# A change to a kernel

A Trainium2 kernel in raw Bass. Each change is traced through the code before it is run; then its result is given, and at the end why.

## The inputs

From the reference program:

~~~python
D_MODEL = 1024
BATCH = 1
SEQ = 512
DEPTH = 1
DEC_BATCH = 8
DEC_SEQ = 16
PAST_LEN = 512
CHUNK = 64
N_MEM = 256
EPS = 1e-6
GDN_HEADS = 4
GDN_DK = 128
GDN_DV = 128
GDN_CONV = 4
GDN_QK = GDN_HEADS * GDN_DK
GDN_V = GDN_HEADS * GDN_DV
GDN_CONV_DIM = 2 * GDN_QK + GDN_V
SC_DIM = 256
SC_GROUPS = 4
SC_CONV = 3
SB_HEADS = 4
SB_DH = 64
SB_W = SB_HEADS * SB_DH
SB_BLOCK = 128
D_MIX = GDN_V + SC_DIM + SB_W
IN_SIZES = (GDN_QK, GDN_QK, GDN_V, GDN_V, GDN_HEADS, GDN_HEADS,
            SC_DIM, SC_DIM, SC_DIM, SB_W, SB_W, SB_W)
D_IN = 2 * GDN_QK + 2 * GDN_V + 2 * GDN_HEADS + 3 * SC_DIM + 3 * SB_W
MEM_HEADS = 4
MEM_DH = 128
MEM_W = MEM_HEADS * MEM_DH
D_FF = 2816
FFN_CONV = 3
kernel_name = "hybrid_streaming_encoder_step"
F32 = jnp.float32
~~~

The reference program's inputs, by name, type and shape:

~~~text
x_prompt: float32 [1, 512, 1024]
x_sample: float32 [8, 16, 1024]
mem_prompt: float32 [1, 256, 1024]
state_gdn: float32 [1, 8, 4, 128, 128]
cache_gdn_conv: float32 [1, 8, 3, 1536]
cache_sc_conv: float32 [1, 8, 2, 256]
cache_sb_k: float32 [1, 8, 512, 4, 64]
cache_sb_v: float32 [1, 8, 512, 4, 64]
cache_mem_k: float32 [1, 8, 256, 4, 128]
cache_mem_v: float32 [1, 8, 256, 4, 128]
cache_ffn_conv: float32 [1, 8, 2, 2816]
norm_mix_g: float32 [1, 1024]
w_in: float32 [1, 1024, 3592]
gdn_conv_w: float32 [1, 4, 1536]
gdn_A_log: float32 [1, 4]
gdn_dt_bias: float32 [1, 4]
gdn_norm_g: float32 [1, 128]
sc_conv_w: float32 [1, 3, 256]
sc_norm_g: float32 [1, 256]
sb_norm_g: float32 [1, 256]
w_mix_out: float32 [1, 1024, 1024]
norm_mem_g: float32 [1, 1024]
mem_in_norm_g: float32 [1, 1024]
w_mq: float32 [1, 1024, 512]
w_mk: float32 [1, 1024, 512]
w_mv: float32 [1, 1024, 512]
mq_norm_g: float32 [1, 128]
mk_norm_g: float32 [1, 128]
w_mo: float32 [1, 512, 1024]
norm_ffn_g: float32 [1, 1024]
w_gate: float32 [1, 1024, 2816]
w_up: float32 [1, 1024, 2816]
ffn_conv_w: float32 [1, 3, 2816]
w_down: float32 [1, 2816, 1024]
~~~

## The kernel

This version passes the check below. Parts that the changes do not touch are left out, as marked.

~~~python
import concourse.bass as bass
from concourse import mybir
from contextlib import ExitStack
import math
F32 = mybir.dt.float32
F32R = mybir.dt.float32r
ALU = mybir.AluOpType
ACT = mybir.ActivationFunctionType
AX = mybir.AxisListType
P = 128
D_MODEL, SEQ, DEC_BATCH, DEC_SEQ, PAST_LEN = 1024, 512, 8, 16, 512
KD = D_MODEL // P
TOK = SEQ + DEC_BATCH * DEC_SEQ
PT = SEQ // P
NT = TOK // P
HALF = TOK // 2
N_MEM, EPS = 256, 1e-6
# ... lines 18 to 22 left out
FT = D_FF // P
# ... lines 24 to 29 left out
BLK = 2048
# ... lines 31 to 49 left out
R3 = R2 + 6 * BLK * 4
# ... lines 51 to 59 left out
R5 = R3 + FT * TOK * 4
MEMV = R5 + NT * 2048 + 2 * TOK * 4 + HEADS * N_MEM * 4
def hybrid_step(nc, A, O):
    ctx = ExitStack()
    with ctx:
        at_r5 = [R5]
        def at(name, shape, offset, dt=F32):
            return nc.alloc_sbuf_tensor_at(name, shape, dt, offset=offset)
# ... lines 68 to 78 left out
        xres = at("xres", [P, NT, D_MODEL], R0)
# ... lines 80 to 84 left out
        att_m = [at(f"att_m{n}", [P, 648], R0 + 5152 * n + 2560 if n < 3 else MEMV) for n in range(DEEP)]
        att_t = [t[:, 0:640] for t in att_m]
        hhi = at("hhi", [P, KD, TOK], R1, F32R)
        hlo = at("hlo", [P, KD, TOK], R1 + KD * TOK * 4, F32R)
        junk_mk = at("junk_mk", [P, HEADS, P], R3)
        SLOT = (EARLY, EARLY + 4096, EARLY + 8192, MEMV - 4096, RF, RF + 4096,
                R3 + 12 * TOK * 4, R3 + 12 * TOK * 4 + 4096)
# ... lines 92 to 97 left out
        LT = [at(f"LT{n}", [P, HEADS, P], R5 + TILE * n) for n in range(NT)]
        BT = TILE // 2
        XTb = [at(f"XTb{n}", [P, HEADS, BLOCK], R0 + TILE * (1, 1, 3, 3, 5)[n] + BT * (n % 2)) for n in range(NT)]
        Xb = [at(f"Xb{n}", [P, HEADS, BLOCK], MEMV - 4096 + BT * n if n < PT else R0 + TILE * 5 + BT) for n in range(NT)]
        lmb = [at(f"lmb{n}", [P, HEADS, BLOCK], MEMV + BT * n if n < PT else CQ + BT * (n - PT)) for n in range(LM_RING)]
# ... lines 103 to 105 left out
        kmT = [at(f"kmT{n}", [P, HEADS, N_MEM], EARLY + 4096 * n if n < 3 else R5 + 3328 + 4096 * (n - 3) if n < 5
                  else R1 + 4096 * (n - 5)) for n in range(DEC_BATCH)]
        vmask = [at(f"vmask{n}", [P, DEC_BATCH, P], R5 + 4096 * n) for n in range(2)]
# ... lines 109 to 113 left out
        mxhi = at("mxhi", [P, KD, TOK], R3 + 4 * TOK * 4, F32R)
# ... lines 115 to 119 left out
        sqM = [at(f"sqM{n}", [P, TOK], R3 + 30720 + 2560 * n) for n in range(HEADS)]
        qrow = at("qrow", [P, TOK], R3 + 30720 + 2560 * HEADS)
# ... lines 122 to 125 left out
        qkvz = at("qkvz", [P, 16, TOK], R3)
        cq = at("cq", [P, 2, TOK], CQ)
        cq_odd = [at(f"cq_odd{n}", [P, SEQ], o) for n, o in enumerate((R0 + 18016, R3 + 38912))]
        yb = at("yb", [P, 2, TOK], YB)
        kT = at("kT", [P, 2, TOK], KT)
        xT = at("xT", [P, KD, TOK], R3)
        sqx = [at(f"sqx{n}", [P, 2, TOK], EARLY + 5120 * n) for n in range(3)]
        xhi = at("xhi", [P, KD, TOK], R0, F32R)
        xlo = at("xlo", [P, KD, TOK], R3 + KD * TOK * 4, F32R)
        SQX = (0, 1, 2, 1)
        mrow = [at(f"mrow{n}", [P, D_MODEL], CQ + 4096 * n) for n in range(2)]
        rx = at("rx", [P, TOK], YB)
        rcol = at("rcol", [P, NT], YB + TOK * 4)
        qm = at("qm", [P, HEADS, TOK], R3)
        omhi = at("omhi", [P, HEADS, TOK], R3 + 10240, F32R)
# ... lines 141 to 146 stand in the diff
        probT = [at(f"probT{n}", [P, HEADS, 2, P], R3 + 38912 + 4096 * n) for n in range(2)]
        qz = [at(f"qz{n}", [P, HEADS, P], (EARLY + 12288, R5 + 11520)[n]) for n in range(2)]
        oms = at("oms", [P, HEADS, P], R3 + 30720)
        mkout = at("mkout", [P, 2, 512], R3 + 51200)
        pz = [at(f"pz{n}", [P, HEADS, 2, P], RF + 2 * TILE * n) for n in range(2)]
        act = at("act", [P, FT, TOK], R3)
        half_block = KD // 2
        S_HI = [EARLY + 5120 * n for n in range(3)] + [R0 + 14848]
        S_LO = [R5 + 3328 + 5120 * n for n in range(3)]
        shi = [at(f"shi{n}", [P, half_block, HALF], o, F32R) for n, o in enumerate(S_HI)]
        u1, u2, u3 = [at(f"u{n + 1}", [P, HALF], R5 + 3328 + 15360 + HALF * 4 * n) for n in range(3)]
        v1, v2, v3 = [at(f"v{n + 1}", [P, HALF], (RF + 3 * TILE, R0 + 12288, R0 + 13568)[n]) for n in range(3)]
        lead_hi, lead_lo = [at(f"lead_{n}", [P, LEAD, TOK], R0 + LEAD * TOK * 4 * i, F32R) for i, n in enumerate(("hi", "lo"))]
        first_hi, first_lo = [at(f"first_{n}", [P, FIRST, TOK], EARLY + FIRST * TOK * 4 * i, F32R) for i, n in enumerate(("hi", "lo"))]
# ... lines 161 to 163 left out
        w8pad = at("w8pad", [P, KD, 32], MEMV)
        memkT = keep("memkT", [P, HEADS, N_MEM])
        assert at_r5[0] == MEMV
# ... lines 167 to 172 left out
        xn3 = [at(f"xn3{n}", [P, D_MODEL], at_r5[0] - 2 * 2688 - 4096 * (2 - n)) for n in range(2)]
        junk3 = at("junk3", [P, D_MODEL], at_r5[0] - 2 * 2688)
        ident = keep("ident", [P, P])
# ... lines 176 to 189 left out
        xq = {(0, 0): at("xq11", [P, half_block, HALF], RF), (0, 1): at("xq12", [P, half_block, HALF], at_ones),
              (1, 0): at("xq21", [P, half_block, HALF], R3 + 51200), (1, 1): at("xq22", [P, half_block, HALF], R3 + 46080)}
# ... lines 192 to 194 left out
        own8 = keep("own8", [P, DEC_BATCH])
        add4 = keep("add4", [P, 8])
# ... lines 197 to 202 stand in the diff
            return v.rearrange("p (a b) -> p a b", b=dims[-1]) if len(dims) == 2 else v
        w8raw, cacheT, cacheS = lane("w8", KD, 8), lane("cacheT", 12, 24), lane("cacheS", 2, 16)
# ... lines 205 to 225 left out
        flanes = at("flanes", [P, FT * 19], R5)
        fcw = flanes[:, 0:FT * 3].rearrange("p (a b) -> p a b", b=3)
        cacheF = flanes[:, FT * 3:FT * 19].rearrange("p (a b) -> p a b", b=16)
        fcst = at("fcst", [P, FT, 18], R5 + 1696)
        assert at_r5[0] <= 229344, at_r5[0]
        bank = [ctx.enter_context(nc.psum_tensor(f"bank{b}", [P, 512], F32)) for b in range(8)]
        bank_full = [sem(f"bank_full{b}") for b in range(8)]
        bank_free = [sem(f"bank_free{b}") for b in range(8)]
# ... lines 234 to 240 stand in the diff
            *[f"k_cache_loaded{n}" for n in range(DEC_BATCH)], "yb_ready", "apart_zero", "apart_ready", "A_ready", "q_blocks", "past_ready", "st_loaded", "vm_ready", "sqf_ready", "rf_ready", "y_ready",
            "yhi_ready", "ylo_ready", "xres_loaded", "gm_loaded", "f_loaded", "qroot_ready", "qscale_ready",
            "max_ready", "prob_ready", "om_hi", "qz_ready", "ffn_conv", "ffn_silu", "ahi_ready",
            "alo_ready", "out_sb", "out_mk", "out_mv", "out_rows", "out_frows", "out_pstate", "out_sstate",
            "quarters", "s_raw", "s_hi", "s_lo", *[f"t{n}_{k}" for n in ("raw", "hi", "lo") for k in ("gate", "up")],
# ... lines 246 to 248 left out
        def quad(b):
            return bank[b][:, :].rearrange("p (a b) -> p a b", a=4)
# ... lines 251 to 254 left out
        def act_slots(n):
# ... lines 256 to 258 left out
            return (first_hi[:, j, :], first_lo[:, j, :]) if j < FIRST else (hhi[:, j - FIRST, :], hlo[:, j - FIRST, :])
        def last_level(i):
            return LEVELS - 2 if i < PT else SAMPLE_LEVELS - 1
        def half64(g):
            return slice(BLOCK * g, BLOCK * g + BLOCK)
# ... lines 264 to 272 left out
        use = {}
# ... lines 274 to 278 left out
        def filled(eng, key):
            b, n = use[key]
            eng.wait_ge(bank_full[b], n)
            return b
        def evacuated(eng, key):
            b, n = use[key]
            eng.wait_ge(bank_free[b], n)
# ... lines 286 to 291 left out
        def lo_cut(eng, i):
            mine = sum(on_dve(j) == on_dve(i) for j in range(i + 1))
            eng.wait_ge(s["w_lo_dve" if on_dve(i) else "w_lo_ready"], mine)
        def passed(eng, key):
            kind, what = ends[key]
            if kind == "bank":
                filled(eng, what)
            else:
                eng.wait_ge(s["kstep"], what)
# ... lines 301 to 322 left out
        B_MK = [rows(A["w_mk"], k, 4, 0) for k in (0, 4)]
# ... lines 324 to 331 left out
        def wv(t, i):
            _, nk, n = blocks[i]
# ... lines 334 to 357 left out
        def _(pe):
            T = nc.tensor
            def take(key, long=False, at=None):
                at = "long" if long else at or ring[0]
                b = rings[at][ring_at[at] % len(rings[at])]
                ring_at[at] += 1
                turns[b] += 1
                use[key] = (b, turns[b])
                if turns[b] > 1:
                    pe.wait_ge(bank_free[b], turns[b] - 1)
                return b
            def done(ins, key):
                ins.then_inc(bank_full[use[key][0]], 1)
# ... lines 371 to 407 left out
            def unit(name, i, c, h, at="bulk", ks=range(KD)):
# ... lines 409 to 413 left out
                for k in ks:
                    T.matmul(o, wh[:, k, cs], hhi[:, k, hs], start=(k == 0), stop=False)
                    T.matmul(o, wh[:, k, cs], hlo[:, k, hs], start=False, stop=False)
                    ins = T.matmul(o, wl[:, k, cs], hhi[:, k, hs], start=False, stop=(k == KD - 1))
# ... lines 418 to 432 left out
            def down(name, half, blks, left, tiles, ready=None, behind=lambda i: None, cut=lo_cut):
# ... lines 434 to 437 left out
                for i in blks:
                    cut(pe, i)
                    wh, wl = wv(whi, i), wv(wlo, i)
                    for kk in range(blocks[i][1]):
                        if ready:
                            ready(half, k)
                        hi, lo = left(half, k)
                        for t in range(tiles):
                            o = bank[bs[t]][:, :]
                            T.matmul(o, hi[:, t * P:(t + 1) * P], wh[:, kk, :], start=(k == 0), stop=False)
                            T.matmul(o, hi[:, t * P:(t + 1) * P], wl[:, kk, :], start=False, stop=False)
                            ins = T.matmul(o, lo[:, t * P:(t + 1) * P], wh[:, kk, :], start=False, stop=(k == nk - 1))
# ... lines 450 to 457 left out
                    behind(i)
            def rows_tiles(name, half, blks, left, ts):
# ... lines 460 to 462 left out
                for i in blks:
# ... lines 464 to 466 left out
                    for b, t in zip(bs, ts):
                        tt = slice(t * P, (t + 1) * P)
                        for kk in range(blocks[i][1]):
                            hi, lo = left(half, k + kk)
                            T.matmul(bank[b][:, :], hi[:, tt], wh[:, kk, :], start=(k + kk == 0), stop=False)
                            T.matmul(bank[b][:, :], hi[:, tt], wl[:, kk, :], start=False, stop=False)
                            ins = T.matmul(bank[b][:, :], lo[:, tt], wh[:, kk, :], start=False, stop=(k + kk == nk - 1))
# ... lines 474 to 476 left out
                    if ts[-1] == NT - 1:
                        if k < nk:
# ... lines 479 to 492 stand in the diff
                    hp, h2 = divmod(x, 2)
                    b = take(("z", n, 0))
# ... lines 495 to 501 left out
                for b2 in range(2):
                    bt = 2 * x + b2
                    pe.wait_ge(s[f"k_cache_loaded{bt}"], 16)
                    for hp in range(2):
                        g = 2 * b2 + hp
                        r = slice(32 * g, 32 * g + 32)
# ... lines 508 to 513 left out
            def turn_probs(n):
# ... lines 515 to 517 left out
                lo = 640 - nb * P
                for g in range((nb + 3) // 4):
                    b = take(("AT", n, g))
                    for j in range(4 * g, min(nb, 4 * g + 4)):
                        ins = T.transpose(bank[b][:, (j % 4) * P:(j % 4 + 1) * P],
                                          att_a[n % DEEP][:, lo + j * P:lo + (j + 1) * P], ident[:, :])
# ... lines 524 to 599 left out
            across(("cq", 0), B_CQ, hhi, hlo, ready=lambda c, k: pe.wait_ge(s["hlo_ready"], k + 1) if c == 0 else None)
            ring[0], ring_at["main"] = "main", 2
            pe.wait_ge(s["w8_ready"], 1)
            pe.wait_ge(s["hf_ready"], KD)
# ... lines 604 to 823 left out
            for i in range(PT):
                tt = slice(i * P, (i + 1) * P)
# ... lines 826 to 874 left out
            down("out", 0, B_OUT[0], left_y, NT, ready_y)
            ring[0] = "tail"
# ... lines 877 to 884 stand in the diff
                wh, wl = wv(whi, blks[part]), wv(wlo, blks[part])
                for kk in range(4):
                    k = 4 * part + kk
                    for t in range(2):
                        o, tt = bank[bs[t]][:, :], slice(t * P, (t + 1) * P)
                        T.matmul(o, mhi[:, k, tt], wh[:, kk, :], start=(k == 0), stop=False)
                        T.matmul(o, mhi[:, k, tt], wl[:, kk, :], start=False, stop=False)
                        ins = T.matmul(o, mlo[:, k, tt], wh[:, kk, :], start=False, stop=(k == KD - 1))
                        if k == KD - 1:
                            done(ins, (name, 0, t))
                    if kk < 3:
                        behind(kk)
                if part == 0:
                    step(ins, blks[0])
                else:
# ... lines 900 to 910 stand in the diff
                evacuated(pe, ("mk", 0, t))
                b = take(("memkT", t))
                for h in range(HEADS):
                    ins = T.transpose(bank[b][:, h * P:(h + 1) * P], mkout[:, t, h * P:(h + 1) * P], ident[:, :])
                done(ins, ("memkT", t))
            across(("mq", 1), B_MQ[1], hhi, hlo, cs=(1,))
            mv_banks = [take(("mv", 0, t)) for t in range(2)]
            def query_sums(kk):
                if kk == 1:
# ... lines 920 to 928 left out
            def query_columns():
# ... lines 930 to 932 left out
                for t in range(NT):
                    ins = T.matmul(bank[b][:, HEADS * t:HEADS * t + HEADS], qrow[:, t * P:(t + 1) * P],
                                   ident[:, :].rearrange("p (g r) -> p g r", r=32)[:, :, 0], start=True, stop=True)
                done(ins, ("mqc", 0))
            memory_rows("mv", B_MV, 0, mv_banks, behind=query_sums)
# ... lines 938 to 948 left out
            def mem_probs(i):
                pe.wait_ge(s["prob_ready"], i + 1)
                for g in range(2):
                    b = take(("pT", i, g))
                    for j in range(4):
                        h, nb = 2 * g + j // 2, j % 2
                        ins = T.transpose(bank[b][:, j * P:(j + 1) * P], probs[i % 2][:, h, nb * P:(nb + 1) * P],
                                          ident[:, :])
# ... lines 957 to 969 left out
            def sample_scores():
                pe.wait_ge(s["qz_ready"], 3)
                for g in range(2):
                    b = take(("ms", PT, g))
                    for j in range(2):
                        h = 2 * g + j
                        for b2 in range(2):
                            for p in range(DEC_BATCH // 2):
                                bt, r = 2 * p + b2, slice(32 * p, 32 * p + 32)
# ... lines 979 to 983 left out
            def sample_values():
# ... lines 985 to 987 left out
                for h in range(HEADS):
                    for nb in range(2):
                        for b2 in range(2):
                            for p in range(DEC_BATCH // 2):
                                bt, r = 2 * p + b2, slice(32 * p, 32 * p + 32)
# ... lines 993 to 997 left out
            def turn_sample_values():
                evacuated(pe, ("oms", 0))
                b = take(("om", PT))
                for h in range(HEADS):
                    ins = T.transpose(bank[b][:, h * P:(h + 1) * P], oms[:, h, :], ident[:, :])
                done(ins, ("om", PT))
            def mem_out(n, *halves):
# ... lines 1005 to 1012 stand in the diff
            mem_scores(1)
            memory_rows("mv", B_MV, 1, mv_banks)
            for i in range(NT):
# ... lines 1016 to 1020 left out
                    mem_values(i - 1)
                mem_probs(i)
# ... lines 1023 to 1045 stand in the diff
                i, name = gu_block(kind, j), (kind, j)
                lo_cut(pe, i)
                wh, wl = wv(whi, i), wv(wlo, i)
# ... lines 1049 to 1059 left out
                def x_part(c, k):
                    return quarter(hhi, c, k), quarter(hlo, c, k)
# ... lines 1062 to 1072 left out
                use[name, 1, 1] = use[name, 1, 0] if kind == "up" else use[name, "p5"]
                ends[i] = ("bank", (name, 1, 0))
            for j in range(1, FT // 2):
                for kind in ("gate", "up"):
                    if j in SEVEN[kind]:
                        seven(kind, j)
                    else:
                        across((kind, j), gu_block(kind, j), hhi, hlo)
# ... lines 1081 to 1087 left out
        def _(sp):
# ... lines 1089 to 1102 left out
            D(mrow[0][:, :], A["mem_prompt"][0:P, :]).then_inc(s["mrow_loaded"], 16)
            D(mrow[1][:, :], A["mem_prompt"][P:2 * P, :]).then_inc(s["mrow_loaded"], 16)
# ... lines 1105 to 1158 left out
            D(memT[:, :, :], A["memT"]).then_inc(s["memT_loaded"], 16)
# ... lines 1160 to 1166 left out
            for i in range(B_MK[0], B_MO[0][0] + 1):
                load_w(i)
                if i == B_MQ[1]:
                    D(gffn[:, :], A["norm_ffn_g"].partition_broadcast(P)).then_inc(s["gm_loaded"], 16)
# ... lines 1171 to 1208 left out
            for half in range(2):
                for t in range(NT):
                    evacuated(sp, ("dn", half, t))
                    c = slice(512 * half, 512 * half + 512)
                    dst = O["y_prompt"][t * P:(t + 1) * P, c] if t < PT else O["y_sample"][:, c]
                    D(dst, xres[:, t, c]).then_inc(s["out_y"], 16)
# ... lines 1215 to 1218 left out
        def _(pool):
# ... lines 1220 to 1240 left out
            G.tensor_tensor(add4[:, :], add4[:, :], ident[:, 96:104], ALU.add).then_inc(s["add4_ready"], 1)
            pool.wait_ge(s["small_loaded"], 16)
            G.tensor_copy(w8pad[:, :, 0:8], w8raw[:, :, :]).then_inc(s["w8_ready"], 1)
            pool.wait_ge(s["hhi_ready"], KD)
# ... lines 1245 to 1247 left out
            pool.wait_ge(s["mk_rstd"], 1)
# ... lines 1249 to 1314 left out
            def beta_source(i):
                if i >= 2:
                    filled(pool, ("brow", i - 2))
                G.tensor_tensor(rsrc[i % 2][1][:, :, :], spread(ident[:, :], 1, [P, HEADS, P]),
# ... lines 1319 to 1324 left out
            for i in range(NT):
# ... lines 1326 to 1329 left out
                G.tensor_tensor(XTb[i][:, :, :], spread(bident[:, :], 1, [P, HEADS, BLOCK]), XTb[i][:, :, :], ALU.subtract)\
# ... lines 1331 to 1352 left out
            for n, f in enumerate(GN):
# ... lines 1354 to 1356 left out
                G.tensor_tensor(mxlo[:, f, :], mixed(f), mxhi[:, f, :].bitcast(F32), ALU.subtract)\
                    .then_inc(s["ylo_ready"], 1)
            passed(pool, B_MV[1])
# ... lines 1360 to 1368 stand in the diff
            def weight_sums(kind, j):
                i, t = gu_block(kind, j), traw[kind]
# ... lines 1371 to 1373 left out
                G.tensor_tensor(t[:, 0], corner(w, 0, 1), corner(w, 0, 0), ALU.subtract)
                G.tensor_tensor(corner(w, 0, 1), corner(w, 1, 1), corner(w, 0, 1), ALU.subtract).then_inc(s["traw_" + kind], 1)
                pool.wait_ge(s["traw_" + kind], 2 * seventh(kind, j) - 1)
                link(G.tensor_tensor(t[:, 1], corner(w, 1, 1), t[:, 0], ALU.subtract))
                G.tensor_tensor(t[:, 2], corner(w, 1, 0), t[:, 1], ALU.subtract).then_inc(s["traw_" + kind], 1)
# ... lines 1379 to 1383 left out
        def _(act_e):
# ... lines 1385 to 1402 left out
                    e.wait_ge(s["traw_" + kind], 2 * seventh(kind, j))
                    V(thi[kind][:, :, :, :], traw[kind][:, :, :, :], ACT.Copy).then_inc(s["thi_" + kind], 1)
# ... lines 1405 to 1414 stand in the diff
            e.wait_ge(s["gains_loaded"], 16)
            def token_hi(p):
# ... lines 1417 to 1435 left out
            for h in range(2):
                b = filled(e, ("rx", h))
                ins = V(rx[:, h * HALF:(h + 1) * HALF], bank[b][:, 0:HALF], ACT.Ln, bias=epsc[:, :], scale=1.0 / D_MODEL)
# ... lines 1439 to 1441 left out
            for k in range(KD):
                e.wait_ge(s["hf_ready"], k + 1)
                V(hhi[:, k, :], xT[:, k, :], ACT.Copy).then_inc(s["hhi_ready"], 1)
# ... lines 1445 to 1451 left out
            e.wait_ge(s["mrow_loaded"], 32)
# ... lines 1453 to 1455 left out
            rstd(0, 2, sem="mk_rstd")
# ... lines 1457 to 1497 left out
            def to_sbuf_half(dst, key, h):
                b = filled(e, key)
                V(dst[:, h * HALF:(h + 1) * HALF], bank[b][:, 0:HALF], ACT.Copy).then_inc(bank_free[b], 1)
# ... lines 1501 to 1525 left out
            def samples_to_yc():
                b = filled(e, ("oc", 2))
                for h2 in range(2):
                    r = slice(64 * h2, 64 * h2 + 64)
                    for hp in range(2):
                        src = bank[b][r, :].rearrange("p (b a q t) -> p b a q t", b=DEC_BATCH, a=2, q=2)[:, :, hp, h2, :]
# ... lines 1532 to 1606 left out
            for i in range(NT):
# ... lines 1608 to 1620 left out
                V(scr[6 + i % 2][:, :, :], quad(b), ACT.Exp).then_inc(bank_free[b], 1)
# ... lines 1622 to 1650 left out
            def w_part(i):
                b = filled(e, ("wT", i))
                if i < PT:
                    ins = V(scr[6 + i % 2][:, :, :], quad(b), ACT.Copy, scale=-1.0)
                else:
                    for n in range(2):
                        ins = V(apart(apart_w[:, n, :, :], n), apart(quad(b), n), ACT.Copy, scale=-1.0)
                ins.then_inc(bank_free[b], 1)
            def vn_part(i):
                b = filled(e, ("vn", i))
                V((smp_vn if i == PT else scr[8 + i % 2])[:, :, :], quad(b), ACT.Copy).then_inc(bank_free[b], 1)
            def o_part(i):
                b = filled(e, ("o", i) if i < PT else ("oT", 0))
                V(qkvz[:, 0:HEADS, i * P:(i + 1) * P], quad(b), ACT.Copy).then_inc(bank_free[b], 1)
# ... lines 1665 to 1679 left out
            for i in range(PT):
# ... lines 1681 to 1687 left out
                elif i == 1:
                    b = filled(e, ("o", PT))
                    V(smp_o[:, :, :], quad(b), ACT.Copy).then_inc(bank_free[b], 1)
# ... lines 1691 to 1701 left out
            def square_rows(n, base, name, junk):
                for half in range(2):
                    evacuated(e, (name, half, n))
# ... lines 1705 to 1711 stand in the diff
                ins = V(mhi[:, k, :], memT[:, k, :], ACT.Copy, scale=gains[:, 1, k:k + 1])
            ins.then_inc(s["mem_hi"], 1)
            for n in range(NT):
                if n == PT:
                    cut_hi(B_MK[0])
# ... lines 1717 to 1723 stand in the diff
            for t in range(2):
                b = filled(e, ("mk", 0, t))
# ... lines 1726 to 1729 left out
                rstd(17 + 4 * t, HEADS, DK, sem="mk_rstd")
# ... lines 1731 to 1739 left out
            for t in range(2):
                b = filled(e, ("memkT", t))
                V(memkT[:, :, t * P:(t + 1) * P], quad(b), ACT.Copy).then_inc(bank_free[b], 1)
# ... lines 1743 to 1768 left out
            def om_part(i):
                b = filled(e, ("om", i))
                V(omhi[:, :, i * P:(i + 1) * P], quad(b), ACT.Copy).then_inc(s["om_hi"], 1)
            def sample_probs_turned():
                e.wait_ge(s["pz_ready"], 1)
                for g in range(2):
                    b = filled(e, ("pT", PT, g))
                    for n in range(2):
                        ins = V(apart(pz[n][:, 2 * g:2 * g + 2, :, :].rearrange("p h n t -> p (h n) t"), n), apart(quad(b), n), ACT.Copy)
# ... lines 1778 to 1780 left out
            for i in range(NT):
# ... lines 1782 to 1790 left out
                    cut_hi(B_MO[1][0])
                if i >= 3:
# ... lines 1793 to 1808 stand in the diff
                if n >= LEAD + FIRST + KD:
                    passed(e, ("dn",) + divmod(n - FIRST - KD, FT))
# ... lines 1811 to 1830 left out
            for j in range(FT // 2):
# ... lines 1832 to 1838 left out
                for c in range(2):
# ... lines 1840 to 1845 left out
                    if ct == 0:
                        for c0 in range(2):
                            conv_half(c0, (("gate", 0), c0, 0), 0)
                        norm_hi("norm3", 4)
# ... lines 1850 to 1881 left out
        def _(dve):
# ... lines 1883 to 1888 left out
            def cut_lo(i):
# ... lines 1890 to 1892 left out
                dve.wait_ge(s["w_hi_ready"], i + 1)
                V.tensor_tensor(wv(wlo, i), wv(wraw, i), wv(whi, i).bitcast(F32), ALU.subtract)\
# ... lines 1895 to 1908 stand in the diff
            def hidden_lo(k):
                dve.wait_ge(s["hhi_ready"], k + 1)
                V.tensor_tensor(hlo[:, k, :], xT[:, k, :], hhi[:, k, :].bitcast(F32), ALU.subtract).then_inc(s["hlo_ready"], 1)
            def token_lo(k):
                dve.wait_ge(s["xhi_ready"], k + 1)
                V.scalar_tensor_tensor(out=xlo[:, k, :], in0=xT[:, k, :], scalar=gains[:, 0, k:k + 1],
                                       in1=xhi[:, k, :].bitcast(F32), op0=ALU.mult, op1=ALU.subtract).then_inc(s["xlo_ready"], 1)
# ... lines 1916 to 1927 left out
            V.tensor_tensor(wlo[0][:, 0:first], wraw[0][:, 0:first], whi[0][:, 0:first].bitcast(F32), ALU.subtract)\
# ... lines 1929 to 1933 left out
            V.tensor_tensor(wlo[0][:, first:BLK], wraw[0][:, first:BLK], whi[0][:, first:BLK].bitcast(F32), ALU.subtract)\
# ... lines 1935 to 1960 left out
            for h2 in range(2):
                r = slice(64 * h2, 64 * h2 + 64)
# ... lines 1963 to 2114 left out
            for i in range(NT):
# ... lines 2116 to 2123 left out
                V.tensor_tensor(qkD[i][:, :, :], quad(b), d, ALU.mult).then_inc(bank_free[b], 1)
                b = filled(dve, ("kk", i))
                V.tensor_tensor(LT[i][:, :, :], quad(b), d, ALU.mult).then_inc(bank_free[b], 1)
# ... lines 2127 to 2130 left out
                V.tensor_tensor(LT[i][:, :, :], LT[i][:, :, :], quad(b), ALU.mult).then_inc(bank_free[b], 1)
# ... lines 2132 to 2151 left out
            for n, (l, i) in enumerate(LM_ORDER):
# ... lines 2153 to 2159 left out
                if l < last_level(i):
                    V.tensor_tensor(XTb[i][:, :, :], XTb[i][:, :, :], packed(b), ALU.subtract).then_inc(bank_free[b], 1)
# ... lines 2162 to 2202 left out
            for i in range(PT):
                b = filled(dve, ("dS", i))
                if i == 0:
                    V.tensor_copy(stP[0][:, :, :], quad(b)).then_inc(bank_free[b], 1)
# ... lines 2207 to 2233 left out
            def add_res(name, half, t):
                b = filled(dve, (name, half, t))
                c = slice(512 * half, 512 * half + 512)
                V.tensor_tensor(xres[:, t, c], xres[:, t, c], bank[b][:, :], ALU.add).then_inc(bank_free[b], 1)
# ... lines 2238 to 2250 stand in the diff
                if n == 2:
                    cut_lo(B_OUT[1][1])
            dve.wait_ge(s["gm_loaded"], 16)
            dve.wait_ge(s["mem_hi"], 1)
            for k in range(KD):
                ins = V.scalar_tensor_tensor(out=mlo[:, k, :], in0=memT[:, k, :], scalar=gains[:, 1, k:k + 1],
                                             in1=mhi[:, k, :].bitcast(F32), op0=ALU.mult, op1=ALU.subtract)
            ins.then_inc(s["mem_lo"], 1)
            for n in range(NT):
                if n == PT:
                    cut_lo(B_MK[0])
                add_res("out", 1, n)
                if n == PT:
                    cut_lo(B_MK[1])
                scaled_rows("norm2", n, 7, gmem, xn2)
                if n >= 1:
                    norm_lo("norm2", n - 1)
            norm_lo("norm2", PT)
            cut_lo(B_MQ[0])
            for n in range(2):
                ins = V.memset(qz[n][:, :, :], 0.0)
            ins.then_inc(s["qz_ready"], 1)
            cut_lo(B_MQ[1])
            for t in range(2):
                dve.wait_ge(s["mk_rstd"], 2 + t)
                c = slice(17 + 4 * t, 21 + 4 * t)
                link(V.tensor_scalar(stat[:, 1, c], stat[:, 2, c], stat[:, 2, t:t + 1], None, ALU.mult))
                b = filled(dve, ("mk", 0, t))
# ... lines 2279 to 2299 left out
            def om_part(i):
                dve.wait_ge(s["om_hi"], i + 1)
                b, _ = use[("om", i)]
                c = slice(i * P, (i + 1) * P)
                V.tensor_tensor(omlo[:, :, c], quad(b), omhi[:, :, c].bitcast(F32), ALU.subtract).then_inc(bank_free[b], 1)
# ... lines 2305 to 2320 left out
            for i in range(NT):
# ... lines 2322 to 2340 left out
                if i >= 3:
                    scaled_rows("norm3", i - 3, 12, gffn, xn3)
                if i == 3:
                    cut_lo(B_GU[0][0])
            norm_lo("norm3", 0)
            om_part(PT)
            scaled_rows("norm3", 2, 12, gffn, xn3)
            add_mem(3)
            norm_lo("norm3", 1)
            scaled_rows("norm3", 3, 12, gffn, xn3)
            norm_lo("norm3", 2)
            add_mem(4)
            dve.wait_ge(s["f_loaded"], 16)
            scaled_rows("norm3", 4, 12, gffn, xn3)
# ... lines 2355 to 2358 left out
            norm_lo("norm3", 3)
            norm_lo("norm3", 4)
            def act_lo(n):
                half, k = divmod(n, FT)
                dve.wait_ge(s["ahi_ready"], n + 1)
                hi, lo = act_slots(n)
                V.tensor_tensor(lo, act[:, k, :], hi.bitcast(F32), ALU.subtract).then_inc(s["alo_ready"], 1)
# ... lines 2366 to 2374 stand in the diff
                dve.wait_ge(s["quarters"], 2)
                raw = [t[:, :, :] for t in sraw]
                link(V.tensor_tensor(raw[0], x(1, 0), x(1, 1), ALU.add))
                V.tensor_tensor(raw[2], x(0, 0), x(1, 0), ALU.subtract)
                link(V.tensor_tensor(raw[1], raw[0], x(0, 0), ALU.subtract))
                V.tensor_tensor(raw[3], x(0, 1), raw[1], ALU.subtract).then_inc(s["s_raw"], 4)
            def token_sums_lo():
                for n in range(4):
                    dve.wait_ge(s["s_hi"], n + 1)
                    V.tensor_tensor(slo[n][:, :, :], sraw[n][:, :, :], shi[n][:, :, :].bitcast(F32), ALU.subtract)\
                        .then_inc(s["s_lo"], 1)
            def weight_sums(kind, j):
# ... lines 2387 to 2392 left out
                V.tensor_tensor(t[:, 0], corner(w, 0, 1), corner(w, 0, 0), ALU.subtract)
                V.tensor_tensor(corner(w, 0, 1), corner(w, 1, 1), corner(w, 0, 1), ALU.subtract).then_inc(s["traw_" + kind], 1)
                dve.wait_ge(s["traw_" + kind], 2 * seventh(kind, j) - 1)
                link(V.tensor_tensor(t[:, 1], corner(w, 1, 1), t[:, 0], ALU.subtract))
                V.tensor_tensor(t[:, 2], corner(w, 1, 0), t[:, 1], ALU.subtract).then_inc(s["traw_" + kind], 1)
            def weight_sums_lo(kind, j):
                dve.wait_ge(s["thi_" + kind], seventh(kind, j))
                V.tensor_tensor(tlo[kind][:, :, :, :], traw[kind][:, :, :, :], thi[kind][:, :, :, :].bitcast(F32), ALU.subtract)\
                    .then_inc(s["tlo_" + kind], 1)
            def times(ct, h, other):
                hs = slice(h * HALF, (h + 1) * HALF)
# ... lines 2404 to 2541 left out
def kernel(**inputs):
# ... lines 2543 to 2549 left out
    for name, a in given.items():
        arrays[f"in_{name}"] = _np.ascontiguousarray(a)
        A[name] = nc.dram_tensor(f"in_{name}", a.shape, F32, kind="ExternalInput").ap()
    for name, shape, _ in _OUTS:
        O[name] = nc.dram_tensor(f"out_{name}", shape, F32, kind="ExternalOutput").ap()
# ... lines 2555 to 2562 left out
~~~

## The check

Each version is built for the chip and then run in the instruction-level simulator with its race detector on. The run must end, and the outputs must be finite and agree with the reference within bounds. A version can fail by a data race, a semaphore race, a deadlock, NaN or inf, wrong values, a read of memory that it has not written, or a refusal by the build. The simulator fills memory that was never written with NaN and refuses most reads of bytes that still belong to an earlier tile. The race detector takes semaphore waits and drains, with what follows from them, as order. Queue order serves between TensorE's matmuls and transposes, except in the row-tile case below; on another engine it does not order a compute instruction's write after an earlier compute instruction's read, whatever the distance. It also counts as data races, when nothing orders them, two engines on one PSUM bank and 32-partition quadrant, reads included; two matmuls from different row tiles of one tiling mode into one bank and quadrant; and two Pool instructions in which different Q7 cores both read or both write the same 16 partitions, the cores being counted from each operand's start partition. A wait on an engine's compute instruction covers its earlier compute instructions. Most reads of SBUF or PSUM bytes last written under another tensor's name are refused, padding included.

## Change 1, to the kernel above

~~~diff
--- before.py
+++ after.py
@@ -141,6 +141,10 @@
         omlo = at("omlo", [P, HEADS, TOK], R3 + 20480, F32R)
         gmem = at("gmem", [P, D_MODEL], R3 + 30720)
         xn2 = [at(f"xn2{n}", [P, D_MODEL], R3 + 34816 + 4096 * n) for n in range(2)]
+        tn2 = [at(f"tn2{n}", [P, D_MODEL], R3 + 4096 * n) for n in range(2)]
+        tn3 = [at(f"tn3{n}", [P, D_MODEL], R3 + 4096 * n) for n in range(2)]
+        hraw2 = [at(f"hraw2{n}", [P, D_MODEL], MEMV - 4096 + 4096 * n) for n in range(2)]
+        hraw3 = [at(f"hraw3{n}", [P, D_MODEL], R5 + 3328 + 4096 * n) for n in range(2)]
         junk2 = at("junk2", [P, D_MODEL], R3 + 43008)
         gffn = at("gffn", [P, D_MODEL], R3 + 47104)
         probs = [at(f"probs{n}", [P, HEADS, N_MEM], R3 + 30720 + 4096 * n) for n in range(2)]
@@ -197,6 +201,13 @@
         lanes = keep("lanes", [P, LANES])
         epsc = keep("epsc", [P, 1])
         nA = keep("nA", [P, HEADS])
+        NORMS = {"norm2": (tn2, hraw2, 0), "norm3": (tn3, hraw3, NT)}
+        QT = P // 4
+        TURNS = 4 * 16
+        def by_token(t):
+            return t[:, :].rearrange("p (a k t) -> p k a t", a=4, k=KD)
+        def by_feature(t, n):
+            return t[:, :, n * P:(n + 1) * P].rearrange("p k (a t) -> p k a t", a=4)
         def lane(name, *dims):
             c, n = LANE_AT[name]
             v = lanes[:, c:c + n]
@@ -234,7 +245,7 @@
         w_loaded = [sem(f"w_loaded{n}") for n in range(3)]
         s = {n: sem(n) for n in (
             "eps_ready", "ident_ready", "consts", "small_loaded", "gains_loaded", "w_first", "w_first_lo", *[f"x_loaded{n}" for n in range(X_PARTS)], "ones_ready", "xhi_ready", "xlo_ready", "sqx_ready", "sqs_ready", "rx_ready",
-            "hf_ready", "hhi_ready", "hlo_ready", "mrow_loaded", "memT_loaded", "mem_hi", "mem_lo", "mk_rstd", "pz_ready", "rstd_ready", "xn_ready", "h_hi_ready",
+            "hf_ready", "hhi_ready", "hlo_ready", "mrow_loaded", "memT_loaded", "mem_hi", "mem_lo", "mk_rstd", "pz_ready", "rstd_ready", "xn_ready", "tn_ready", "rows_turned", "h_hi_ready", "h_lo_ready",
             "w_hi_ready", "w_lo_ready", "w_lo_dve", "w8_ready", "add4_ready", "kstep", "conv_done", "cq_zeros", "sig_ready", "silu_done", "sq_ready",
             "l2_ready", "ratio_act", "ratio_ready", "decay_row", "decay_src", "beta_src", "gates", "gates_act", "dif_ready", "dt_ready", "dtu_ready", "small_exp",
             "lt_ready", "xt0_ready", "xb_ready", "xt_zero", "lb_ready", "lm_ready", "kd_ready", *[f"v_cache_loaded{n}" for n in range(DEC_BATCH)],
@@ -479,14 +490,6 @@
                             step(ins, i)
                         else:
                             ends[i] = ("bank", (name, half, NT - 1))
-            def turn_rows(kind, n, src, ready):
-                pe.wait_ge(s["xn_ready"], ready)
-                for g in range(2):
-                    b = take((kind, n, g))
-                    for j in range(4):
-                        ins = T.transpose(bank[b][:, j * P:(j + 1) * P], src[:, (4 * g + j) * P:(4 * g + j + 1) * P],
-                                          ident[:, :])
-                    done(ins, (kind, n, g))
             def scores(n):
                 kind, x, i = SB_ITEMS[n]
                 if kind == "p":
@@ -877,8 +880,6 @@
             rows_tiles("out", 1, B_OUT[1], left_y, (0, 1))
             for n in range(2, NT):
                 rows_tiles("out", 1, B_OUT[1], left_y, (n,))
-                for t in ((0, 1) if n == 2 else (n - 1,)):
-                    turn_rows("norm2", t, xn2[t % 2], t + 1)
             pe.wait_ge(s["mem_lo"], 1)
             def memory_rows(name, blks, part, bs, behind=lambda kk: None):
                 lo_cut(pe, blks[part])
@@ -900,11 +901,8 @@
                     ends[blks[1]] = ("bank", (name, 0, 1))
             mk_banks = [take(("mk", 0, t)) for t in range(2)]
             memory_rows("mk", B_MK, 0, mk_banks)
-            memory_rows("mk", B_MK, 1, mk_banks,
-                        behind=lambda kk: turn_rows("norm2", PT, xn2[PT % 2], NT) if kk == 0 else None)
-            for n in range(NT):
-                for g in range(2):
-                    evacuated(pe, ("norm2", n, g))
+            memory_rows("mk", B_MK, 1, mk_banks)
+            pe.wait_ge(s["h_lo_ready"], NT)
             across(("mq", 0), B_MQ[0], hhi, hlo)
             across(("mq", 1), B_MQ[1], hhi, hlo, cs=(0,))
             for t in range(2):
@@ -1005,8 +1003,6 @@
                 evacuated(pe, ("om", n))
                 for half in halves or range(2):
                     rows_tiles("mo", half, B_MO[half], lambda h, k: (omhi[:, k, :], omlo[:, k, :]), (n,))
-            def turn_norm3(n):
-                turn_rows("norm3", n, xn3[n % 2], NT + n + 1)
             ring[0] = "all"
             ring_at["all"] = mv_banks[1] + 1
             mem_scores(0)
@@ -1023,23 +1019,13 @@
                 if i >= 2:
                     mem_out(i - 2)
             sample_values()
-            turn_norm3(0)
+            mem_out(3)
             turn_sample_values()
-            mem_out(3)
-            turn_norm3(1)
-            mem_out(PT, 0)
-            turn_norm3(2)
-            mem_out(PT, 1)
-            turn_norm3(3)
-            for n in range(3):
-                for g in range(2):
-                    evacuated(pe, ("norm3", n, g))
+            mem_out(PT)
+            pe.wait_ge(s["h_lo_ready"], NT + 3)
             across_half(("gate", 0), B_GU[0][0], 0)
-            turn_norm3(4)
             across_half(("up", 0), B_GU[0][1], 0)
-            for n in range(3, NT):
-                for g in range(2):
-                    evacuated(pe, ("norm3", n, g))
+            pe.wait_ge(s["h_lo_ready"], NT + NT)
             across_half(("gate", 0), B_GU[0][0], 1)
             across_half(("up", 0), B_GU[0][1], 1)
             def seven(kind, j):
@@ -1360,9 +1346,7 @@
             for n in range(2):
                 ins = G.memset(pz[n][:, :, :, :], 0.0)
             ins.then_inc(s["pz_ready"], 1)
-            for n in range(3):
-                for g in range(2):
-                    evacuated(pool, ("norm3", n, g))
+            pool.wait_ge(s["h_lo_ready"], NT + 3)
             for k in range(2):
                 G.tensor_tensor(xq[0, k][:, :, :], quarter(hhi, 0, k).bitcast(F32), quarter(hlo, 0, k).bitcast(F32), ALU.add)\
                     .then_inc(s["quarters"], 1)
@@ -1405,10 +1389,13 @@
             def rstd(col, n=1, width=D_MODEL, sem="rstd_ready"):
                 link(V(stat[:, 1, col:col + n], stat[:, 0, col:col + n], ACT.Ln, bias=epsc[:, :], scale=1.0 / width))
                 V(stat[:, 2, col:col + n], stat[:, 1, col:col + n], ACT.Exp, scale=-0.5).then_inc(s[sem], 1)
-            def hi_part(kind, n, dst):
-                for g in range(2):
-                    b = filled(e, (kind, n, g))
-                    V(dst[:, 4 * g:4 * g + 4], quad(b), ACT.Copy).then_inc(s["h_hi_ready"], 1)
+            def turn_rows(kind, n):
+                src, dst, at = NORMS[kind]
+                e.wait_ge(s["tn_ready"], at + n + 1)
+                for a in range(4):
+                    nc.scalar.dma_start(dst[n % 2][:, 256 * a:256 * a + 256].rearrange("(b r) c -> b r c", b=4),
+                                        src[n % 2][QT * a:QT * a + QT, :].rearrange("r (b c) -> b r c", b=4))\
+                        .then_inc(s["rows_turned"], 16)
             LN_EXP = "natural_log_exp_and_others"
             e.preload_act_table_set(LN_EXP)
             e.wait_ge(s["eps_ready"], 1)
@@ -1705,7 +1692,9 @@
                 link(V(junk[:, :], xres[:, n, :], ACT.Square, accum_out=stat[:, 0, base + n:base + n + 1]))
                 rstd(base + n)
             def norm_hi(kind, n):
-                hi_part(kind, n, hhi[:, :, n * P:(n + 1) * P])
+                _, raw, at = NORMS[kind]
+                e.wait_ge(s["rows_turned"], TURNS * (at + n + 1))
+                V(by_feature(hhi, n), by_token(raw[n % 2]), ACT.Copy).then_inc(s["h_hi_ready"], 1)
             cut_hi(B_OUT[1][1])
             e.wait_ge(s["memT_loaded"], 16)
             for k in range(KD):
@@ -1717,7 +1706,11 @@
                     cut_hi(B_MK[1])
                 square_rows(n, 7, "out", junk2)
                 if n >= 1:
-                    norm_hi("norm2", n - 1)
+                    turn_rows("norm2", n - 1)
+                if n >= 2:
+                    norm_hi("norm2", n - 2)
+            turn_rows("norm2", PT)
+            norm_hi("norm2", PT - 1)
             norm_hi("norm2", PT)
             cut_hi(B_MQ[0])
             cut_hi(B_MQ[1])
@@ -1793,16 +1786,22 @@
                     square_rows(i - 3, 12, "mo", junk3)
                 if i == 3:
                     cut_hi(B_GU[0][0])
+                if i == PT:
+                    turn_rows("norm3", 0)
             square_rows(2, 12, "mo", junk3)
             b = filled(e, ("oms", 0))
             V(oms[:, :, :], quad(b), ACT.Copy).then_inc(bank_free[b], 1)
+            turn_rows("norm3", 1)
             norm_hi("norm3", 0)
             om_part(PT)
+            turn_rows("norm3", 2)
             norm_hi("norm3", 1)
             square_rows(3, 12, "mo", junk3)
             norm_hi("norm3", 2)
+            turn_rows("norm3", 3)
             square_rows(4, 12, "mo", junk3)
             cut_hi(27)
+            turn_rows("norm3", 4)
             norm_hi("norm3", 3)
             def act_hi(n):
                 half, k = divmod(n, FT)
@@ -1895,14 +1894,6 @@
                     .then_inc(s["w_lo_dve"], 1)
             for t in cb:
                 V.memset(t[:, 0:PAD], 0.0)
-            def lo_part(kind, n, hi, lo):
-                for g in range(2):
-                    lo_part.count += 1
-                    dve.wait_ge(s["h_hi_ready"], lo_part.count)
-                    b, _ = use[(kind, n, g)]
-                    V.tensor_tensor(lo[:, 4 * g:4 * g + 4], quad(b), hi[:, 4 * g:4 * g + 4].bitcast(F32), ALU.subtract)\
-                        .then_inc(bank_free[b], 1)
-            lo_part.count = 0
             def hidden(k):
                 V.scalar_tensor_tensor(out=xT[:, k, :], in0=xT[:, k, :], scalar=gains[:, 0, k:k + 1], in1=rx[:, :],
                                        op0=ALU.mult, op1=ALU.mult).then_inc(s["hf_ready"], 1)
@@ -2238,13 +2229,18 @@
             def scaled_rows(kind, n, base, g, xn):
                 evacuated(dve, ({"norm2": "out", "norm3": "mo"}[kind], 1, n))
                 dve.wait_ge(s["rstd_ready"], {"norm2": 1, "norm3": 1 + NT}[kind] + n)
-                if n >= 2:
-                    filled(dve, (kind, n - 2, 1))
                 V.scalar_tensor_tensor(out=xn[n % 2][:, :], in0=xres[:, n, :], scalar=stat[:, 2, base + n:base + n + 1],
                                        in1=g[:, :], op0=ALU.mult, op1=ALU.mult).then_inc(s["xn_ready"], 1)
+                tn, _, at = NORMS[kind]
+                dve.wait_ge(s["xn_ready"], at + n + 1)
+                if n >= 2:
+                    dve.wait_ge(s["rows_turned"], TURNS * (at + n - 1))
+                V.transpose(tn[n % 2][:, :], xn[n % 2][:, :].rearrange("p (k b c) -> p b k c", k=KD, b=4)).then_inc(s["tn_ready"], 1)
             def norm_lo(kind, n):
-                c = slice(n * P, (n + 1) * P)
-                lo_part(kind, n, hhi[:, :, c], hlo[:, :, c])
+                _, raw, at = NORMS[kind]
+                dve.wait_ge(s["h_hi_ready"], at + n + 1)
+                V.tensor_tensor(by_feature(hlo, n), by_token(raw[n % 2]), by_feature(hhi, n).bitcast(F32), ALU.subtract)\
+                    .then_inc(s["h_lo_ready"], 1)
             dve.wait_ge(s["xres_loaded"], 32)
             for n in range(NT):
                 add_res("out", 0, n)
@@ -2366,9 +2362,7 @@
             def token_sums():
                 def x(c, k):
                     return xq[c, k][:, :, :]
-                for n in range(NT):
-                    for g in range(2):
-                        evacuated(dve, ("norm3", n, g))
+                dve.wait_ge(s["h_lo_ready"], NT + NT)
                 for k in range(2):
                     ins = V.tensor_tensor(x(1, k), quarter(hhi, 1, k).bitcast(F32), quarter(hlo, 1, k).bitcast(F32), ALU.add)
                 link(ins)
~~~

### Trace

1. The diff, hunk by hunk.
- Buffers: `tn2`/`tn3` at R3 and R3+4096, `hraw2` at MEMV-4096 and MEMV, `hraw3` at R5+3328 and R5+7424, each [P, 1024] fp32.
- Constants: `NORMS`, `QT` = 32, `TURNS` = 64, and the views `by_token` and `by_feature`.
- Semaphores `tn_ready`, `rows_turned`, `h_lo_ready` are added.
- PE: `turn_rows` and every call of it go. The `norm2`/`norm3` bank waits become waits on `h_lo_ready` (5, 8, 10). `mem_out` is reordered.
- Pool: the `norm3` bank waits become `h_lo_ready` >= 8.
- ACT: `hi_part` goes. `turn_rows` issues four DMAs per tile, and `norm_hi` reads `hraw` instead of PSUM. In the norm2 loop, `norm_hi` moves from n-1 to n-2.
- ACT, norm3: `turn_rows` calls are interleaved.
- DVE: `lo_part` goes. `scaled_rows` gains a 32x32-block transpose, `norm_lo` reads `hraw`, and `token_sums` waits `h_lo_ready` >= 10.

2. Is the index arithmetic of the new transpose right? The input view "p (k b c) -> p b k c" puts block m = 8b+k at columns 32m. The Trainium skill's VectorE page says a DVE transpose gives independent 32x32 blocks. So tn[32a+c, 256b+32k+t] = xn[32a+t, 128k+32b+c].
The DMA for quarter a gives hraw[32b+r, 256a+c] = tn[32a+r, 256b+c]. With c = 32k+t that is xn[32a+t, 128k+32b+r], which is feature 32b+r of block k and token 32a+t.
`by_token` reads column (a k t) as [k, a, t], and `by_feature` puts it at token 32a+t of tile n. The values agree with a full transpose.

3. Are the DMA patterns legal? The source view "r (b c) -> b r c" has dim 0 stepping 256 elements and dim 1 stepping partitions. The destination "(b r) c -> b r c" steps 32 partitions in dim 0 and one in dim 1. The Trainium skill's DMA page says a non-leading dim that steps whole partitions builds and runs but lands in the wrong bytes on the chip. Whether the simulator addresses it flatly is not printed. This stays an open hazard, possible but not settled by the lines.

4. Counts. `tn_ready` reaches n+1 per norm2 tile and 5+n+1 for norm3, since `at` is 0 and then NT = 5. `xn_ready` has the same count, so `dve.wait_ge(s["xn_ready"], at + n + 1)` is met by the instruction before it. `rows_turned` gains 4*16 = 64 per tile, which agrees with `TURNS`. `h_hi_ready` and `h_lo_ready` now gain one per tile instead of two, and every printed wait uses the new count.

5. The norm2 handshake between ACT and DVE, run by hand. ACT:
- n=0: `square_rows(0, ...)`.
- n=1: `square_rows(1, ...)`, `turn_rows("norm2", 0)`. The test `if n >= 2` is false, so there is no `norm_hi`.
- n=2: `square_rows(2, ...)`, `turn_rows("norm2", 1)`, `norm_hi("norm2", 0)`.

So the first increment of `h_hi_ready` comes after `square_rows(2, 7, "out", junk2)` on ACT.

DVE, whose loop the diff leaves as it was:
- n=0: `add_res("out", 1, 0)`, `scaled_rows("norm2", 0, ...)`.
- n=1: `add_res("out", 1, 1)`, `scaled_rows("norm2", 1, ...)`, then `if n >= 1: norm_lo("norm2", n - 1)`, which is `norm_lo("norm2", 0)`.
- n=2: `add_res("out", 1, 2)`, and so on.

What does `norm_lo("norm2", 0)` need? Its line is `dve.wait_ge(s["h_hi_ready"], at + n + 1)`, which is >= 1. What does `square_rows(2)` need? `for half in range(2): evacuated(e, (name, half, n))` waits for the bank of ("out", 1, 2) to be freed.

6. Who frees that bank? `add_res` does, with `.then_inc(bank_free[b], 1)`, and for ("out", 1, 2) this is DVE's n=2 trip, after `norm_lo("norm2", 0)`. Could an earlier increment meet the wait? `evacuated` waits for the use's own turn number, and `take` lets turn n of a bank begin only after turn n-1 was freed. The count of turn n therefore comes only from that use's own evacuation.
Could `scaled_rows` at n=1 stall first? It needs `rstd_ready` 1+1 = 2, which ACT's n=1 `square_rows` gives. With n < 2 there is no `rows_turned` wait. DVE does arrive at `norm_lo(0)`.

7. The cycle is closed. ACT stands in `square_rows(2)` for `add_res("out", 1, 2)`. DVE stands in `norm_lo("norm2", 0)` for `h_hi_ready` >= 1. That increment is in `norm_hi("norm2", 0)`, behind ACT's wait in program order. Nothing else increments `h_hi_ready`: `hi_part`, the old producer, is removed.
In the old code `norm_hi("norm2", 0)` ran in ACT's n=1 trip, before `square_rows(2)`, so the old pairing was consistent. Moving ACT back by one trip without moving DVE makes the cycle. It depends on no timing.

8. Does PE change this? `rows_tiles("out", 1, ..., (2,))` can fill its bank without either engine, but filling is not freeing. Later, `pe.wait_ge(s["h_lo_ready"], NT)` would starve as well.

9. Is `rows_turned` itself sound? At n=2 ACT would issue turn 1's DMAs before waiting for 64 in `norm_hi(0)`. `turn_rows(1)` needs only `tn_ready` >= 2, which DVE reaches without any `rows_turned` wait. Were the loop to get there, turn 0's and turn 1's DMAs could share the semaphore in flight. The same page warns that such a wait can pass before the earlier DMA has landed. ACT is stuck before turn 1 is issued, so this overlap is not met first.

10. norm3 on DVE: the printed order is `scaled_rows(2)`, `add_mem(3)`, `norm_lo(1)`, `scaled_rows(3)`. ACT's `norm_hi(1)` comes before `square_rows(3)` there, so no like cycle shows in those lines. Some lines around it are left out.

11. Weighing. The mutual wait of step 7 occurs on every schedule, at norm2's third tile. The shared `rows_turned` lies behind it. The patterns of step 3 come one trip earlier, in `turn_rows("norm2", 0)`, or at build, but whether the simulator or builder objects is not shown. The forecast is a deadlock between ACT in `square_rows(2, 7, "out", junk2)` and DVE in `norm_lo("norm2", 0)`.

Verdict before the run: it deadlocks (chance of passing: 3 in 100).

### Result

The version was refused by the build.

~~~text
AssertionError: Cannot rearrange SBTensorHandle or PSumTensorHandle across different partitions
  line 2549, in kernel: hybrid_step(nc, A, O)
  line 1367, in hybrid_step: @block.scalar
  line 1709, in _: turn_rows("norm2", n - 1)
  line 1396, in turn_rows: nc.scalar.dma_start(dst[n % 2][:, 256 * a:256 * a + 256].rearrange("(b r) c -> b r c", b=4),
~~~

## Trying a fix

Step 3 left the pattern open: line 1396's `"(b r) c -> b r c"` splits `hraw2`'s partitions, and the build refuses it. The repair needs plain 32-partition slices, sixteen per tile. Behind it wait step 7's cycle and step 9's shared `rows_turned`, in norm3 too; both are mended here.

~~~diff
--- before.py
+++ after.py
@@ -204,5 +204,7 @@
         NORMS = {"norm2": (tn2, hraw2, 0), "norm3": (tn3, hraw3, NT)}
         QT = P // 4
-        TURNS = 4 * 16
+        TURNS = 16 * 16
+        def rows_landed(eng, m):
+            eng.wait_ge(s[f"rows_turned{m % 2}"], TURNS * (m // 2 + 1))
         def by_token(t):
             return t[:, :].rearrange("p (a k t) -> p k a t", a=4, k=KD)
@@ -246,5 +248,5 @@
         s = {n: sem(n) for n in (
             "eps_ready", "ident_ready", "consts", "small_loaded", "gains_loaded", "w_first", "w_first_lo", *[f"x_loaded{n}" for n in range(X_PARTS)], "ones_ready", "xhi_ready", "xlo_ready", "sqx_ready", "sqs_ready", "rx_ready",
-            "hf_ready", "hhi_ready", "hlo_ready", "mrow_loaded", "memT_loaded", "mem_hi", "mem_lo", "mk_rstd", "pz_ready", "rstd_ready", "xn_ready", "tn_ready", "rows_turned", "h_hi_ready", "h_lo_ready",
+            "hf_ready", "hhi_ready", "hlo_ready", "mrow_loaded", "memT_loaded", "mem_hi", "mem_lo", "mk_rstd", "pz_ready", "rstd_ready", "xn_ready", "tn_ready", "rows_turned0", "rows_turned1", "h_hi_ready", "h_lo_ready",
             "w_hi_ready", "w_lo_ready", "w_lo_dve", "w8_ready", "add4_ready", "kstep", "conv_done", "cq_zeros", "sig_ready", "silu_done", "sq_ready",
             "l2_ready", "ratio_act", "ratio_ready", "decay_row", "decay_src", "beta_src", "gates", "gates_act", "dif_ready", "dt_ready", "dtu_ready", "small_exp",
@@ -1394,7 +1396,8 @@
                 e.wait_ge(s["tn_ready"], at + n + 1)
                 for a in range(4):
-                    nc.scalar.dma_start(dst[n % 2][:, 256 * a:256 * a + 256].rearrange("(b r) c -> b r c", b=4),
-                                        src[n % 2][QT * a:QT * a + QT, :].rearrange("r (b c) -> b r c", b=4))\
-                        .then_inc(s["rows_turned"], 16)
+                    for b in range(4):
+                        nc.scalar.dma_start(dst[n % 2][QT * b:QT * b + QT, 256 * a:256 * a + 256],
+                                            src[n % 2][QT * a:QT * a + QT, 256 * b:256 * b + 256])\
+                            .then_inc(s[f"rows_turned{(at + n) % 2}"], 16)
             LN_EXP = "natural_log_exp_and_others"
             e.preload_act_table_set(LN_EXP)
@@ -1694,5 +1697,5 @@
             def norm_hi(kind, n):
                 _, raw, at = NORMS[kind]
-                e.wait_ge(s["rows_turned"], TURNS * (at + n + 1))
+                rows_landed(e, at + n)
                 V(by_feature(hhi, n), by_token(raw[n % 2]), ACT.Copy).then_inc(s["h_hi_ready"], 1)
             cut_hi(B_OUT[1][1])
@@ -2235,5 +2238,5 @@
                 dve.wait_ge(s["xn_ready"], at + n + 1)
                 if n >= 2:
-                    dve.wait_ge(s["rows_turned"], TURNS * (at + n - 1))
+                    rows_landed(dve, at + n - 2)
                 V.transpose(tn[n % 2][:, :], xn[n % 2][:, :].rearrange("p (k b c) -> p b k c", k=KD, b=4)).then_inc(s["tn_ready"], 1)
             def norm_lo(kind, n):
@@ -2259,7 +2262,8 @@
                 if n == PT:
                     cut_lo(B_MK[1])
+                if n >= 2:
+                    norm_lo("norm2", n - 2)
                 scaled_rows("norm2", n, 7, gmem, xn2)
-                if n >= 1:
-                    norm_lo("norm2", n - 1)
+            norm_lo("norm2", PT - 1)
             norm_lo("norm2", PT)
             cut_lo(B_MQ[0])
~~~

Sliced DMAs need no partition rearrange; each tile counts 256. Alternating semaphores let a turn's increments begin only after the same parity's previous wait. DVE now reaches `norm_lo(n - 2)` after `add_res(n)`, so ACT can pass `square_rows(n)`, and before `tn_ready` permits `hraw` reuse. Risks: one more semaphore, the unbuilt `V.transpose` with a four-dimensional input and flat output, and `tn3` over `qm` or other left-out buffers. These keep the chance moderate. Chance of passing: 57 in 100.

The patched version passed the check.

The run confirms that the version with plain 32-partition slices builds, ends and agrees within bounds; it was not run on a chip. The patch cures the fault. The later `norm_lo` and the split semaphore were not tested alone. It gives up DVE's `norm_lo` one tile behind, now two in norm2. Moving ACT's `norm_hi` back to n-1 was another place to break that cycle.

## Why change 1 failed

The message decides the case: this builder's `rearrange` refuses a view of a raw Bass on-chip tensor (an `SBTensorHandle` or `PSumTensorHandle`) that splits the partitions. The Trainium skill's DMA page says that a view such as `(k p) f -> p k f` builds and runs but mis-addresses; here the build stops it first. The source view `"r (b c) -> b r c"`, with the partitions in dim 1, was never reached. Before the change, `T.transpose` into PSUM crossed the partitions, and its operands were plain column slices.

On a chip. The build refuses this version, so no program exists and nothing reaches a chip.

The trace in hindsight. Step 3 went wrong. It described the right line, "32 partitions in dim 0 and one in dim 1", then took the DMA page's "builds and runs" as covering this builder and left the operand "an open hazard". Step 11 ranked it below the cycle, though it noted that it comes earlier "or at build". A legality question about a `rearrange` is met while the program is traced, before any wait runs. The split `(b r)` was printed.

Steps 5 to 7 describe a cycle that the printed order supports, but no run showed it: the build stopped first. The patched version removes it by having DVE run `norm_lo("norm2", n - 2)` after `add_res` in trip n.

Step 9's shared semaphore is also absent there, split into `rows_turned0` and `rows_turned1`; no run tested it either. A small slip in step 4: "instead of two" fits `h_hi_ready` only, since `h_lo_ready` is new in this change.

To carry over. When a change adds a `rearrange` on a raw Bass on-chip tensor (an `SBTensorHandle` or `PSumTensorHandle`, as the message has it), check whether the pattern splits or moves dim 0, the partitions, and settle that before tracing any semaphore, since such a split is refused while the program is built.
